# A change to a kernel

A Trainium2 kernel in raw Bass. Each change is traced through the code before it is run; then its result is given, and at the end why.

## The inputs

From the reference program:

~~~python
D_MODEL = 1024
BATCH = 1
SEQ = 1024
DEPTH = 1
DEC_BATCH = 1
DEC_SEQ = 64
PAST_LEN = 2048
CHUNK = 64
NH_A = 4
D_A = 1024
DH_A = D_A // NH_A
D_B = 1024
CONV_W = 31
D_FF = 2816
FFN_CONV_W = 3
EPS = 1e-6
SPLITS = [D_A, 2 * D_A, 3 * D_A, 4 * D_A, 4 * D_A + NH_A, 4 * D_A + 2 * NH_A, 4 * D_A + 2 * NH_A + 2 * D_B]
N_IN = 4 * D_A + 2 * NH_A + 2 * D_B + 2 * D_MODEL
kernel_name = 'mlstm_conformer_hybrid_stream'
_drawn_inputs = setup_inputs
def setup_inputs(seed: int = 0) -> dict:
    key = jax.random.key(seed)
    ks = jax.random.split(key, 32)
    nrm = jax.random.normal
    f32 = jnp.float32
    def gain(k, shape):
        return 1.0 + 0.05 * nrm(k, shape, f32)
    return {
        'x_prompt': nrm(ks[0], (BATCH, SEQ, D_MODEL), f32),
        'x_sample': nrm(ks[1], (DEC_BATCH, DEC_SEQ, D_MODEL), f32),
        'state_mlstm_C': 0.05 * nrm(ks[2], (DEPTH, DEC_BATCH, NH_A, DH_A, DH_A), f32),
        'state_mlstm_n': 0.1 * nrm(ks[3], (DEPTH, DEC_BATCH, NH_A, DH_A), f32),
        'state_mlstm_m': jax.random.uniform(ks[4], (DEPTH, DEC_BATCH, NH_A), f32, 0.0, 2.0),
        'cache_conv': 0.5 * nrm(ks[5], (DEPTH, DEC_BATCH, CONV_W - 1, D_B), f32),
        'cache_ffn_conv': nrm(ks[6], (DEPTH, DEC_BATCH, FFN_CONV_W - 1, 2 * D_FF), f32),
        'norm_mix_pre': gain(ks[7], (DEPTH, D_MODEL)),
        'norm_mix_post': gain(ks[8], (DEPTH, D_MODEL)),
        'norm_ffn_pre': gain(ks[9], (DEPTH, D_MODEL)),
        'norm_ffn_post': gain(ks[10], (DEPTH, D_MODEL)),
        'w_in': nrm(ks[11], (DEPTH, D_MODEL, N_IN), f32) * D_MODEL ** -0.5,
        'b_i': 0.1 * nrm(ks[12], (DEPTH, NH_A), f32),
        'b_f': jnp.linspace(3.0, 6.0, NH_A, dtype=f32)[None, :] + 0.1 * nrm(ks[13], (DEPTH, NH_A), f32),
        'mlstm_norm': gain(ks[14], (DEPTH, D_A)),
        'w_proj_a': nrm(ks[15], (DEPTH, D_A, D_MODEL), f32) * D_A ** -0.5,
        'conv_dw': nrm(ks[16], (DEPTH, CONV_W, D_B), f32) * CONV_W ** -0.5,
        'conv_b': 0.02 * nrm(ks[17], (DEPTH, D_B), f32),
        'conv_ln_g': gain(ks[18], (DEPTH, D_B)),
        'conv_ln_b': 0.02 * nrm(ks[19], (DEPTH, D_B), f32),
        'w_proj_b': nrm(ks[20], (DEPTH, D_B, D_MODEL), f32) * D_B ** -0.5,
        'b_proj_b': 0.02 * nrm(ks[21], (DEPTH, D_MODEL), f32),
        'b_merge': 0.1 * nrm(ks[22], (DEPTH, 2 * D_MODEL), f32),
        'w_out': nrm(ks[23], (DEPTH, D_MODEL, D_MODEL), f32) * D_MODEL ** -0.5,
        'w_up': nrm(ks[24], (DEPTH, D_MODEL, 2 * D_FF), f32) * D_MODEL ** -0.5,
        'ffn_dw': nrm(ks[25], (DEPTH, FFN_CONV_W, 2 * D_FF), f32) * FFN_CONV_W ** -0.5,
        'ffn_dw_b': 0.02 * nrm(ks[26], (DEPTH, 2 * D_FF), f32),
        'w_down': nrm(ks[27], (DEPTH, D_FF, D_MODEL), f32) * D_FF ** -0.5,
    }
def setup_inputs(seed=0):
    import zlib
    import numpy as np
    out = dict(_drawn_inputs(seed))
    spreads = {}
    factors = {'conv_ln_b': 4.615, 'ffn_dw_b': 3.501}
    for name, (base, spread) in spreads.items():
        noise = np.random.default_rng([zlib.crc32(name.encode()), seed]).standard_normal(out[name].shape)
        drawn = base * np.exp(spread * noise) if base else spread * noise
        out[name] = __import__('jax').numpy.asarray(drawn.astype(out[name].dtype))
    for name, factor in factors.items():
        out[name] = (out[name] * factor).astype(out[name].dtype)
    return out
~~~

## The kernel

This version passes the check below. Parts that the changes do not touch are left out, as marked.

~~~python
from contextlib import ExitStack
import concourse.bass as bass
from concourse import mybir
F32 = mybir.dt.float32
F32R = mybir.dt.float32r
ALU = mybir.AluOpType
ACT = mybir.ActivationFunctionType
P = 128
D = 1024
KB = D // P
SEQ, DEC = 1024, 64
S0 = SEQ
T = S0 + DEC
NC = 3
CH = 364
NH, DH = 4, 256
L = 128
NCHUNK = SEQ // L
NSTEP = NCHUNK + 1
VW = DH + 1
CW = 31
HALO = CW - 1
GS0 = HALO + SEQ + HALO
GW = GS0 + DEC
# ... lines 25 to 29 left out
PV = {n: KB * j for j, n in enumerate(("pre", "post", "fpre", "fpost", "mnorm", "convb", "lng", "lnb",
# ... lines 31 to 33 left out
NPAR = PFF + 4 * 2 * FB
PHALF = {n: KB * j for j, n in enumerate(("lng", "lnb", "bga", "bgb"))}
def wd(c):
    return min(CH, T - c * CH)
def cut(c, at=0):
    return slice(at + c * CH, at + c * CH + wd(c))
def in_tiles():
    def pair(k):
        return [("ua", k), ("ub", k)]
# ... lines 43 to 46 left out
    return (pair(0) + pair(1) + [("gate", 0)] + head(0, "kvq") + pair(2) + head(1, "k") + [("v", 2)] + pair(3)
            + [("v", 3)] + head(1, "q") + one("ga", 0, 1) + pair(4) + head(2, "kv") + pair(5) + head(2, "q")
            + one("ga", 1, 3) + pair(6) + head(3, "kv") + pair(7) + head(3, "q") + one("ga", 3, KB)
            + one("gb", 0, 2) + [("mu", 0)] + one("gb", 2, 6) + [("var", 0)] + one("gb", 6, KB) + one("o", 0, KB))
# ... lines 51 to 67 stand in the diff
    k, i = divmod(s - CONV0, CONV_SLOTS)
    return k, i * CW // CONV_SLOTS, (i + 1) * CW // CONV_SLOTS
PASS1 = {SLOT["gb", 2, 0] + 3 * k // 2: k for k in range(KB)}
PASS2 = {SLOT["gb", 6, 0] + 2 * k: k for k in range(KB)}
C_HI = (0, 2, 4, 12, 14, 6, 8, 10)
TANH_OUT = [t for t in IN_TILES if t[0] in ("ga", "gb", "o")]
FFG = ((0, 4), (4, 4), (8, 4), (12, 4), (16, 2))
TAIL_K = 18
TAILC = ((0, 424), (424, 424), (848, 240))
RING = 6
UBW = 2 + SEQ + 2 + DEC
# ... lines 79 to 92 left out
    kind, g, t = FFT[n]
# ... lines 94 to 97 left out
N_WO = 3
PB0, PA0, WO0 = N_IN, N_IN + KB, N_IN + 2 * KB
N_RING = WO0 + N_WO
# ... lines 101 to 124 left out
def up_banks():
    banks, held, wait = {}, {}, {}
    for i, g in enumerate(HEAD):
        banks[g] = i if i < 6 else i % 2
    others = [g for g in FF_ORDER[len(HEAD):] if FFT[g[0]][0] == "up"]
    for i, g in enumerate(others):
# ... lines 131 to 135 left out
                wait[g] = UB_AT[before[0], before[1] if before[1] < 2 else "tail"]
            held[banks[g]] = g
# ... lines 138 to 145 stand in the diff
    scr_c = nc.dram_tensor("scr_c", (KB, P, T), F32, kind="Internal").ap()
    scr_xc = nc.dram_tensor("scr_xc", (KB, P, T), F32, kind="Internal").ap()
# ... lines 148 to 157 left out
    at_rx, at_rz = base, base + 2 * KB * blk
    at_w = at_rz + 2 * KB * blk
    at_c = at_w + 6 * 4096
    class Room:
        def __init__(self, at):
            self.at = at
        def __call__(self, name, shape, dt=F32):
            n = 4
            for s in shape[1:]:
                n *= s
            t = nc.alloc_sbuf_tensor_at(name, shape, dt, offset=self.at)
            self.at += (n + 31) // 32 * 32
            assert self.at <= 229368, (name, self.at)
            return t
    rx = Room(at_rx)("rx", [P, 2 * KB, T], F32R)
    fx = Room(at_rx)("fx", [P, 2 * KB, T])
    rz = Room(at_rz)("rz", [P, 2 * KB, T], F32R)
    fz = Room(at_rz)("fz", [P, 2 * KB, T])
    room = Room(at_w)
    fraw, flo, fhi = [], [], []
# ... lines 178 to 181 left out
    room = Room(at_c)
    pars = room("pars", [P, NPAR])
    ident = room("ident", [P, P])
    ones = room("ones", [P, P])
# ... lines 186 to 190 left out
    eps = room("eps", [P, 1])
    gpar = room("gpar", [NH, 4])
    mouts = room("mouts", [NH, 2])
    drow = room("drow", [NH, 16])
# ... lines 195 to 201 stand in the diff
    r_f = room("r_f", [P, T])
    r_t = room("r_t", [P, T])
    row3 = room("row3", [P, T])
    g4 = room("g4", [P, T])
    room = Room(at_rz + 12 * blk)
    glub = [room(f"glub{s}", [P, GW]) for s in range(2)]
    cacc0 = room("cacc0", [P, AW])
    assert room.at <= at_w
    room = Room(at_rz + 12 * blk)
# ... lines 211 to 213 left out
    room = Room(at_s)
# ... lines 215 to 218 left out
    hn = [room(f"hn{s}", [P, VW]) for s in range(2)]
    zt = [room(f"zt{s}", [P, DH]) for s in range(2)]
# ... lines 221 to 227 stand in the diff
    early = 5
    assert at_s + early * blk <= room.at
    spl = [room(f"spl{s}", [P, T]) for s in range(2)]
    assert room.at <= at_s + KB * blk
    fa = Room(at_s)("fa", [P, KB, T])
    room = Room(at_s + KB * blk)
    csum = room("csum", [P, AW])
    stat = Room(at_s + KB * blk)("stat", [P, T])
    room = Room(at_s + KB * blk)
    oss = Room(room.at)("oss", [P, T])
# ... lines 238 to 240 left out
    room = Room(at_rx)
# ... lines 242 to 250 left out
    room = Room(at_rx)
    at_ub = room.at
    ub = [room(f"ub{s}", [P, UBW]) for s in range(2)]
# ... lines 254 to 257 left out
    assert room.at <= at_rz
    room = Room(at_ub)
    w3raw = room("w3raw", [P, 1024])
    w3hi = room("w3hi", [P, 1024], F32R)
    w3lo = Room(at_ub)("w3lo", [P, 1024], F32R)
    room = Room(at_rz)
    xz = room("xz", [P, KB, T])
    sqz = room("sqz", [P, KB, 424])
    with ExitStack() as ctx:
        ps = ctx.enter_context(nc.psum_tensor("ps", [P, 8 * 512], F32))
        def bank(b, a=0, n=512):
# ... lines 269 to 278 stand in the diff
        x_log = sem("x_log")
        x_r = sem("x_r")
        x32 = sem("x32")
        x_hi = sem("x_hi")
        x_lo = sem("x_lo")
# ... lines 284 to 288 left out
        t_free = sem("t_free")
# ... lines 290 to 387 left out
        @block.sync
        def _(sp):
# ... lines 390 to 427 stand in the diff
                if s >= CONV0 + CONV_SLOTS and (s - CONV0) % CONV_SLOTS == 0 and (s - CONV0) // CONV_SLOTS <= KB:
                    j = (s - CONV0) // CONV_SLOTS - 1
                    sp.wait_ge(conv_fin, j + 1)
                    sp.dma_start(conv_tail[0][:, j, :], glub[j % 2][:, SEQ:SEQ + HALO]).then_inc(tail_out[j % 2], 16)
# ... lines 432 to 438 stand in the diff
                    sp.wait_ge(t_free, EVAC_AT[s - 1])
                    sp.dma_start(scr_gate[name][m], spl[stored % 2][:, :]).then_inc(spl_out[stored % 2], 16)
# ... lines 441 to 555 left out
        def _(pool):
# ... lines 557 to 559 left out
            pool.memset(mask[:, :], 0.0).then_inc(const_set, 1)
            pool.memset(row3[0:NH, :], 1.0).then_inc(const_set, 1)
            for s in range(2):
                pool.memset(glub[s][:, 0:HALO], 0.0).then_inc(const_set, 1)
                pool.memset(vt[s][:, DH:VW], 1.0).then_inc(const_set, 1)
            pool.memset(g4[:, :], 0.0).then_inc(const_set, 1)
            pool.memset(drow[:, :], 0.0).then_inc(const_set, 1)
            pool.wait_ge(const_set, 11)
            pool.affine_select(out=ident[:, :], in_=ident[:, :], compare_op=ALU.not_equal, fill=1.0,
                               base=0, pattern=[[-1, P]], channel_multiplier=1).then_inc(const_set, 1)
            pool.affine_select(out=mask[:, :], in_=mask[:, :], compare_op=ALU.is_ge, fill=-1e30,
# ... lines 571 to 595 stand in the diff
                for j in range(NSTEP):
                    mm = pe.transpose(bank(5, 0, 1536)[:, j * P:(j + 1) * P], g4[:, step_cols(j)], ident[:, :])
                mm.then_inc(g4_t, 1)
            def scores(i):
                h, j = STEPS[i]
                q = qkv[h % 2]
                cols = step_cols(j)
                if i == 0:
                    pe.wait_ge(gt_set, 4)
                if j == 0:
                    pe.wait_ge(t_free, EVAC_AT[last_slot("q", 2 * h + 1)])
# ... lines 607 to 610 left out
                for b in range(4):
                    mm = pe.transpose(bank(2, b * P, P), q[:, b, cols], ident[:, :])
                mm.then_inc(kv_full, 1)
                for b in range(2):
                    mm = pe.matmul(bank(3, 0, L), q[:, b, cols], q[:, 4 + b, cols], start=(b == 0), stop=(b == 1))
                mm.then_inc(s_full, 1)
            def values(i):
                h, j = STEPS[i]
                p = i % 2
                cols = step_cols(j)
# ... lines 621 to 632 left out
                for b in range(2):
                    mm = pe.matmul(bank(6 + b, 0, VW), kw[p][:, b * P:(b + 1) * P], vt[p][:, :], start=True, stop=True)
                mm.then_inc(n_full, 1)
            def rows_out(i):
# ... lines 637 to 639 left out
                for b in range(2):
                    mm = pe.transpose(bank(3, 256 + b * L, L), zt[i % 2][:, b * P:(b + 1) * P], ident[:, :])
                mm.then_inc(z_full, 1)
            sum_x(0)
            tile = {}
# ... lines 645 to 651 stand in the diff
                    else:
                        pe.wait_ge(csq_set, KB)
                    if kind == "mu" and c == 2:
                        pe.matmul(b[:, 0:SEQ - 2 * CH], ones[:, :], csum[:, 2 * CH:SEQ], start=True, stop=True)
                        pe.matmul(b[:, SEQ - 2 * CH:T - 2 * CH], ones[:, :], csum[:, AS0:AW], start=True, stop=True)\
                            .then_inc(grp_done, 1)
                    else:
                        src = csum if kind == "mu" else csq
                        pe.matmul(b, ones[:, :], src[:, cut(c)], start=True, stop=True).then_inc(grp_done, 1)
                else:
                    n = tile.setdefault((kind, k), len(tile))
# ... lines 663 to 676 stand in the diff
                    rows_out(i)
                i = STEP_AT.get(s - 1)
# ... lines 679 to 683 left out
            pe.wait_ge(t_free, EVAC_AT[NS - 1])
# ... lines 685 to 687 left out
            for n in range(KB):
                pe.wait_ge(w_lo, PB0 + n + 1)
                for c in range(NC):
# ... lines 691 to 697 stand in the diff
                for c in range(NC):
                    i = 3 * n + c
                    if i >= 6:
                        pe.wait_ge(mix_step, i - 5)
# ... lines 702 to 708 stand in the diff
            def sum_x1(c):
                pe.wait_ge(x1sum, 2 * c + 2)
                pe.matmul(bank(7, 0, wd(c)), ones[:, :], fa[:, 0, cut(c)], start=True, stop=False)
                pe.matmul(bank(7, 0, wd(c)), ones[:, :], fa[:, 1, cut(c)], start=False, stop=True).then_inc(o_ms, 1)
            for i, (m, c) in enumerate(WO_ORDER):
# ... lines 714 to 717 left out
                if m < N_WO:
                    hi, lo = fhi[(WO0 + m) % 3], flo[(WO0 + m) % 3]
                    if c == 0:
                        pe.wait_ge(w_lo, WO0 + m + 1)
                else:
                    hi, lo = xhi[m - N_WO], xlo[m - N_WO]
                    if c == 0:
                        pe.wait_ge(wx_lo, m - N_WO + 1)
# ... lines 726 to 732 stand in the diff
                    sum_x1(0)
                if i == 16:
# ... lines 735 to 738 left out
            for n, i in FF_ORDER:
                kind, g, t = FFT[n]
                m, c = ff_groups(n)[i]
                if kind == "up":
# ... lines 743 to 749 left out
                    rows, halfway, at = None, None, 0
                    if n == 0 and c < 2:
                        pe.wait_ge(hn_lo, 2 * c + 2)
                    if n == 0 and c == 2:
                        rows = lambda k: (hn_lo, 5 + k // 4)
                    if (n, c) == (0, 0):
# ... lines 756 to 762 stand in the diff
                        pe.wait_ge(w_lo, N_RING + n + 1)
                    k0, nk = FFG[g]
# ... lines 765 to 770 left out
                    for k in range(nk):
                        at = ((m - t * (8 // nk)) * nk + k) * P
                        w = slice(at, at + P)
# ... lines 774 to 776 left out
                        mm = pe.matmul(b, flo[s][:, w], rgh[:, j, cut(c)], start=False, stop=(k == nk - 1))
# ... lines 778 to 780 left out
            def tail_group(c, m):
                at, width = TAILC[c]
# ... lines 783 to 785 left out
                hi, lo = (w3hi, w3lo) if t == 3 else (fhi[(N_RING + n0 + t) % 3], flo[(N_RING + n0 + t) % 3])
# ... lines 787 to 789 left out
                for k in range(4):
# ... lines 791 to 794 left out
                    mm = pe.matmul(b, lo[:, w], rgh[:, j, at:at + width], start=False, stop=(k == 3))
# ... lines 796 to 814 left out
            for k in range(5, KB):
                pe.wait_ge(fsq, 16 + k + 1)
                mm = pe.matmul(bank(0, 0, 240), ones[:, :], sqz[:, k, 0:240], start=False, stop=(k == KB - 1))
            mm.then_inc(fms, 1)
        @block.scalar
        def _(act):
            def whole(n):
                if n == N_RING + N_FF - 1:
                    act.wait_ge(w3_in, 16)
                    act.activation(w3hi[:, :], w3raw[:, :], ACT.Copy).then_inc(w_hi, 1)
                else:
# ... lines 826 to 861 stand in the diff
                act.activation(r_t[0:NH, :], r_t[0:NH, :], ACT.Exp, scale=-1.0).then_inc(gate_act, 1)
                act.wait_ge(gate_act, 2)
                act.activation(r_t[0:NH, :], r_t[0:NH, :], ACT.Ln, bias=1.0).then_inc(gate_act, 1)
            def scores(i):
# ... lines 866 to 870 left out
                act.activation(vt[p][:, 0:DH], bank(2, DH, DH), ACT.Copy).then_inc(kv_copied, 1)
# ... lines 872 to 888 left out
            def root(i):
                p = i % 2
                act.wait_ge(dsm, 4 * i + 4)
                act.activation(sm[p][:, 5:6], sm[p][:, 4:5], ACT.Ln, bias=eps[:, 0:1], scale=1.0 / DH).then_inc(vlog, 1)
                act.wait_ge(vlog, i + 1)
                act.activation(sm[p][:, 6:7], sm[p][:, 5:6], ACT.Exp, scale=-0.5).then_inc(rs_set, 1)
            def rows_out(i):
# ... lines 896 to 900 left out
                for b in range(2):
# ... lines 902 to 909 stand in the diff
                        if k >= 2:
                            act.wait_ge(conv_fin, k - 1)
# ... lines 912 to 923 stand in the diff
                        if before:
# ... lines 925 to 931 stand in the diff
                        .then_inc(t_free, 1)
                elif kind in ("q", "k", "v"):
# ... lines 934 to 937 left out
                    act.activation(qkv[h % 2][:, at, cut(c)], b, ACT.Copy, scale=DH ** -0.5 if kind == "k" else 1.0)\
                        .then_inc(t_free, 1)
                elif kind in ("ga", "gb", "o"):
                    i = TANH_OUT.index((kind, k))
# ... lines 942 to 947 left out
                    bias = 0.0
                    if kind != "o":
                        at = PHALF["b" + kind] + k
                        bias = halfs[:, at:at + 1]
                    act.activation(spl[i % 2][:, cut(c)], b, ACT.Tanh, bias=bias, scale=0.5).then_inc(t_free, 1)
                    if kind == "gb" and c == NC - 1:
                        act.wait_ge(t_free, EVAC_AT[s])
                        act.activation(spl[i % 2][:, :], spl[i % 2][:, :], ACT.Copy, bias=0.5, scale=0.5).then_inc(spl_set, 1)
                elif kind == "mu":
                    act.activation(stat[:, cut(c)], b, ACT.Copy, scale=1.0 / D).then_inc(t_free, 1)
                else:
                    if c == 0:
                        act.wait_ge(xc_set, KB)
                    act.activation(stat[:, cut(c)], b, ACT.Ln, bias=eps[:, 0:1], scale=1.0 / D).then_inc(t_free, 1)
# ... lines 962 to 983 stand in the diff
                    act.activation(g4[64:64 + NH, :], row3[0:NH, :], ACT.Exp, scale=-1.0).then_inc(gate_act, 1)
                    act.activation(g4[96:96 + NH, :], r_i[0:NH, :], ACT.Exp).then_inc(gate_act, 1)
# ... lines 986 to 1004 left out
                if j is not None:
                    at, hi = PHALF["lng"] + j, C_HI[j]
                    act.wait_ge(nt_set, j + 1)
                    act.activation(fz[:, hi, :], fz[:, hi + 1, :], ACT.Tanh, bias=halfs[:, at + KB:at + KB + 1],
                                   scale=halfs[:, at:at + 1]).then_inc(nth, 1)
                    act.wait_ge(nth, 2 * j + 1)
                    act.activation(fz[:, hi + 1, :], fz[:, hi + 1, :], ACT.Identity, bias=halfs[:, at + KB:at + KB + 1],
                                   scale=halfs[:, at:at + 1]).then_inc(nth, 1)
# ... lines 1013 to 1046 left out
            for i, (m, c) in enumerate(WO_ORDER):
# ... lines 1048 to 1051 left out
                act.activation(fa[:, m, cut(c)], bank(i % 6, 0, wd(c)), ACT.Copy,
                               scale=pars[:, PV["post"] + m:PV["post"] + m + 1]).then_inc(o_set, 1)
# ... lines 1054 to 1131 left out
            for c, (at, w) in enumerate(TAILC):
                for m in range(KB):
# ... lines 1134 to 1136 left out
                    act.activation(sqz[:, m, 0:w], fa[:, m, at:at + w], ACT.Square).then_inc(fsq, 1)
            last_r(2)
        @block.vector
        def _(dve):
            def rest(n):
# ... lines 1142 to 1181 stand in the diff
                dve.wait_ge(gate_dve, 1)
                dve.tensor_tensor_scan(r_t[0:NH, :], row3[0:NH, :], r_f[0:NH, :], 0.0, ALU.mult, ALU.add)\
                    .then_inc(gate_dve, 1)
                dve.wait_ge(gate_dve, 2)
                dve.tensor_tensor_scan(row3[0:NH, 0:S0], r_f[0:NH, 0:S0], r_i[0:NH, 0:S0], 0.0, ALU.add, ALU.max)\
                    .then_inc(gate_dve, 1)
                dve.tensor_tensor_scan(row3[0:NH, S0:T], r_f[0:NH, S0:T], r_i[0:NH, S0:T], gpar[:, 2:3],
                                       ALU.add, ALU.max).then_inc(gate_dve, 1)
# ... lines 1190 to 1239 left out
            def values(i):
                h, j = STEPS[i]
                p = i % 2
                if j:
                    n1 = sum(1 for x in STEPS[:i + 1] if x[1])
# ... lines 1245 to 1306 left out
            def add_sum(k):
                dve.wait_ge(conv_fin, k + 1)
                if k:
                    dve.wait_ge(csum_set, k)
                    dve.tensor_tensor(csum[:, :], csum[:, :], cacc[k % 2][:, :], ALU.add).then_inc(csum_set, 1)
                else:
                    dve.tensor_copy(csum[:, :], cacc[0][:, :]).then_inc(csum_set, 1)
            def add_square(j):
                dve.wait_ge(csq_sq, j + 1)
                if j:
                    dve.wait_ge(csq_set, j)
                    dve.tensor_tensor(csq[:, :], csq[:, :], csqt[:, :], ALU.add).then_inc(csq_set, 1)
                else:
# ... lines 1320 to 1344 stand in the diff
                    taps(*todo)
                    if todo[2] == CW:
                        add_sum(todo[0])
                j = PASS1.get(s)
                if j is not None:
                    if j == 0:
                        dve.wait_ge(t_free, EVAC_AT[last_slot("mu", 0)])
                    dve.wait_ge(cs_in[j % 2], 16 * (j // 2 + 1))
                    dve.tensor_tensor(cs[j % 2][:, :], cs[j % 2][:, :], stat[:, :], ALU.subtract).then_inc(xc_set, 1)
# ... lines 1354 to 1370 left out
                if j is not None:
                    dve.wait_ge(nth, 2 * j + 2)
                    hi = C_HI[j]
# ... lines 1374 to 1400 left out
            def mixed(n, c):
# ... lines 1402 to 1410 left out
                dve.tensor_tensor(rz[:, KB + n, cut(c)], mix, rz[:, n, cut(c)].bitcast(F32), ALU.subtract)\
                    .then_inc(mixlo, 1)
            for n in range(KB):
                mixed(n, 0)
                rest(PA0 + n + 1)
                mixed(n, 1), mixed(n, 2)
            rest(PA0 + KB + 1), rest(PA0 + KB + 2)
            for m in range(N_WO, KB):
                dve.wait_ge(wx_hi, m - N_WO + 1)
                dve.tensor_tensor(xlo[m - N_WO][:, :], xraw[m - N_WO][:, :], xhi[m - N_WO][:, :].bitcast(F32), ALU.subtract)\
                    .then_inc(wx_lo, 1)
            def residual(c):
                dve.wait_ge(o_r, 2 * c + 1)
                dve.wait_ge(x_in[c], 32)
                for h in range(2):
                    f = fa[:, 4 * h:4 * h + 4, cut(c)]
                    xh = xc[c % 2][:, 4 * h:4 * h + 4, 0:wd(c)]
                    dve.tensor_tensor(f, f, ra[:, 0:wd(c)].unsqueeze(1).broadcast_to([P, 4, wd(c)]), ALU.mult)\
                        .then_inc(o_scaled, 1)
                    dve.wait_ge(o_scaled, 2 * c + h + 1)
                    dve.tensor_tensor(xh, xh, f, ALU.add).then_inc(x1_set, 1)
            def fold_x1(c):
                dve.wait_ge(x1sq, 2 * c + 2)
                dve.tensor_tensor(fa[:, 0:4, cut(c)], fa[:, 0:4, cut(c)], fa[:, 4:8, cut(c)], ALU.add).then_inc(x1sum, 1)
                dve.wait_ge(x1sum, 2 * c + 1)
                dve.tensor_tensor(fa[:, 0:2, cut(c)], fa[:, 0:2, cut(c)], fa[:, 2:4, cut(c)], ALU.add).then_inc(x1sum, 1)
# ... lines 1437 to 1574 left out
    at = 4 * D
# ... lines 1576 to 1579 left out
    ua, ub, ga, gb = (tiles(w_in[:, at + j * D:at + (j + 1) * D]) for j in range(4))
    pa, pb, wo = tiles(g["w_proj_a"]), tiles(g["w_proj_b"]), tiles(g["w_out"])
    up = tiles(g["w_up"])
    of = {"ua": ua, "ub": ub, "gate": [tiles(gates)[0]], "q": q, "k": k, "v": v, "ga": ga, "gb": gb, "o": o}
# ... lines 1584 to 1588 left out
    for kind, j, t in FFT:
# ... lines 1590 to 1600 left out
    par = np.zeros((P, NPAR), np.float32)
# ... lines 1602 to 1616 left out
    conv_halo = g["cache_conv"][0].reshape(HALO, KB, P).transpose(2, 1, 0).reshape(P, KB * HALO)
# ... lines 1618 to 1623 left out
        args.append(nc.dram_tensor(name, a.shape, F32, kind="ExternalInput").ap())
    for name, shape in (("y_out", (P, KB, T)), ("c_out", (2, P, NH, 2, VW)),
                        ("m_out", (NH, 2)), ("conv_tail", (2, P, KB, HALO)), ("ffn_tail", (P, 8 * FB))):
        args.append(nc.dram_tensor(name, shape, F32, kind="ExternalOutput").ap())
# ... lines 1628 to 1639 left out
~~~

## The check

Each version is built for the chip and then run in the instruction-level simulator with its race detector on. The run must end, and the outputs must be finite and agree with the reference within bounds. A version can fail by a data race, a semaphore race, a deadlock, NaN or inf, wrong values, a read of memory that it has not written, or a refusal by the build. The simulator fills memory that was never written with NaN and refuses most reads of bytes that still belong to an earlier tile.

## Change 1, to the kernel above

~~~diff
--- before.py
+++ after.py
@@ -51,17 +51,30 @@
 IN_TILES = in_tiles()
 IN_W = [t for t in IN_TILES if t[0] not in ("mu", "var")]
 N_IN = len(IN_W)
-SLOTS = [(t, c) for c in range(NC) for t in IN_TILES[:3]] + [(t, c) for t in IN_TILES[3:] for c in range(NC)]
+START = IN_TILES[:3]
+XN = 4
+XW = T // XN
+SLOTS = [(t, c) for c in range(XN) for t in START] + [(t, c) for t in IN_TILES[3:] for c in range(NC)]
 NS = len(SLOTS)
 SLOT = {(kind, k, c): s for s, ((kind, k), c) in enumerate(SLOTS)}
 def last_slot(kind, k):
-    return SLOT[kind, k, NC - 1]
+    return SLOT[kind, k, (XN if (kind, k) in START else NC) - 1]
+def xcut(c):
+    return slice(c * XW, (c + 1) * XW)
+def cols_of(s):
+    t, c = SLOTS[s]
+    return xcut(c) if t in START else cut(c)
+def width(s):
+    return cols_of(s).stop - cols_of(s).start
+def is_last(s):
+    t, c = SLOTS[s]
+    return c == (XN if t in START else NC) - 1
 STEPS = [(h, j) for h in range(NH) for j in range(NSTEP)]
-STEP0 = 34
+STEP0 = 37
 STEP_AT = {STEP0 + 4 * i: i for i in range(len(STEPS))}
 def step_cols(j):
     return slice(j * L, (j + 1) * L) if j < NCHUNK else slice(T - L, T)
-CONV0, CONV_SLOTS = 8, 18
+CONV0, CONV_SLOTS = 11, 18
 def taps_at(s):
     if not CONV0 <= s < CONV0 + CONV_SLOTS * KB:
         return None
@@ -138,8 +151,8 @@
     return banks, wait
 UP_BANK, UP_WAIT = up_banks()
 EVAC_AT, evacs = [], 0
-for (kind_, k_), c_ in SLOTS:
-    evacs += 2 if kind_ == "gate" or (kind_ == "ua" and c_ == 2) else 1
+for s_, ((kind_, k_), c_) in enumerate(SLOTS):
+    evacs += 2 if kind_ == "gate" or (kind_ == "ua" and is_last(s_)) else 1
     EVAC_AT.append(evacs)
 def build(nc, x, wts, par, gate_par, c_in, conv_halo, ffn_halo, y_out, c_out, m_out,
           conv_tail, ffn_tail):
@@ -195,7 +208,7 @@
     fhalo = room("fhalo", [P, 4 * FB])
     chalo = room("chalo", [P, KB * HALO])
     at_s = room.at
-    xsq = [Room(at_rz + s * 4 * KB * CH)(f"xsq{s}", [P, KB, CH]) for s in range(2)]
+    xsq = [Room(at_rz + s * 4 * KB * XW)(f"xsq{s}", [P, KB, XW]) for s in range(2)]
     qkv = [Room(at_rz + s * 6 * blk)(f"qkv{s}", [P, 6, T]) for s in range(2)]
     room = Room(at_rz + 6 * blk)
     r_i = room("r_i", [P, T])
@@ -221,7 +234,7 @@
     zs = [room(f"zs{s}", [P, 2, L]) for s in range(2)]
     sm = [room(f"sm{s}", [P, 8]) for s in range(2)]
     nb = room("nb", [P, T])
-    rst = [Room(room.at + 1472 * c)(f"rst{c}", [P, CH]) for c in range(NC)]
+    rst = [Room(room.at + 4 * XW * c)(f"rst{c}", [P, XW]) for c in range(XN)]
     cacc = [cacc0, room("cacc1", [P, AW])]
     early = (room.at - at_s) // blk
     assert early >= 5
@@ -269,10 +282,11 @@
             return ps[:, b * 512 + a:b * 512 + a + n]
         def sem(name):
             return ctx.enter_context(nc.semaphore(name))
+        par_in = sem("par_in")
         const_in = sem("const_in")
         const_set = sem("const_set")
         half_set = sem("half_set")
-        x_in = [sem(f"x_in{i}") for i in range(2 * NC)]
+        x_in = [sem(f"x_in{i}") for i in range(4 + XN - 2)]
         xsq_set = sem("xsq_set")
         xsum = sem("xsum")
         x_ms = sem("x_ms")
@@ -390,38 +404,40 @@
             def weights(n):
                 at = n if n < N_RING else n + KB - N_WO
                 sp.dma_start(fraw[n % 3][:, :], wts[at]).then_inc(w_in[n % 3], 16)
-            def load_x(c, h):
-                rows = slice(KB + 4 * h, KB + 4 * h + 4)
-                sp.dma_start(fx[:, rows, cut(c)], x[:, 4 * h:4 * h + 4, cut(c)]).then_inc(x_in[2 * c + h], 16)
-            load_x(0, 0), load_x(0, 1)
+            def load_x(c):
+                for h in range(2):
+                    rows = slice(KB + 4 * h, KB + 4 * h + 4)
+                    sp.dma_start(fx[:, rows, xcut(c)], x[:, 4 * h:4 * h + 4, xcut(c)]).then_inc(x_in[2 * c + h if c < 2 else c + 2], 16)
+            load_x(0)
             weights(0)
-            sp.dma_start(pars[:, :], par).then_inc(const_in, 16)
+            sp.dma_start(pars[:, :], par).then_inc(par_in, 16)
+            weights(1)
+            load_x(1)
+            weights(2)
+            sp.dma_start(chalo[:, :], conv_halo).then_inc(const_in, 16)
             sp.dma_start(gpar[:, :], gate_par).then_inc(const_in, 16)
-            weights(1)
-            load_x(1, 0), load_x(1, 1)
-            weights(2)
-            load_x(2, 0), load_x(2, 1)
-            sp.dma_start(chalo[:, :], conv_halo).then_inc(const_in, 16)
             sp.dma_start(fhalo[:, :], ffn_halo).then_inc(const_in, 16)
+            load_x(2)
+            load_x(3)
             tile = 0
             stored = 0
             for s, ((kind, k), c) in enumerate(SLOTS):
-                if c == NC - 1 and kind not in ("mu", "var"):
+                if is_last(s) and kind not in ("mu", "var"):
                     sp.wait_ge(grp_done, s + 1)
                     weights(tile + 3)
                     tile += 1
-                if s == 21:
+                if s == 24:
                     sp.wait_ge(neg_set, 2)
                     sp.dma_start(scr_neg, r_f[0:NH, :]).then_inc(neg_out, 16)
                     sp.wait_ge(gate_dve, 12)
                     sp.dma_start(m_out, mouts[:, :]).then_inc(m_sto, 16)
-                if s == 24:
+                if s == 27:
                     sp.wait_ge(drow_set, 2)
                     sp.dma_start(scr_dec, drow[:, :]).then_inc(dec_out, 16)
                     sp.wait_ge(neg_out, 16)
                     sp.dma_start(nb[:, :], scr_neg[0].partition_broadcast(P)).then_inc(nb_in, 16)
                     sp.dma_start(cb[1][:, :, :], c_in[:, 0]).then_inc(cb_in, 16)
-                if s == 26:
+                if s == 29:
                     sp.wait_ge(dec_out, 16)
                     for h in range(NH):
                         sp.dma_start(decs[:, h, :], scr_dec[h].partition_broadcast(P)).then_inc(decs_in, 16)
@@ -432,7 +448,7 @@
                     sp.dma_start(conv_tail[1][:, j, :], glub[j % 2][:, GW - HALO:GW]).then_inc(tail_out[j % 2], 16)
                     sp.dma_start(scr_c[j][:, 0:SEQ], cacc[j % 2][:, 0:SEQ]).then_inc(c_sto[j % 2], 16)
                     sp.dma_start(scr_c[j][:, SEQ:T], cacc[j % 2][:, AS0:AW]).then_inc(c_sto[j % 2], 16)
-                if s and SLOTS[s - 1][1] == NC - 1 and SLOTS[s - 1][0] in TANH_OUT:
+                if s and is_last(s - 1) and SLOTS[s - 1][0] in TANH_OUT:
                     name, m = SLOTS[s - 1][0]
                     if name == "gb":
                         sp.wait_ge(spl_set, m + 1)
@@ -571,25 +587,30 @@
                                base=0, pattern=[[1, L]], channel_multiplier=-1).then_inc(const_set, 1)
             pool.memset(row3[0:NH, 0:SEQ:L], 0.0).then_inc(const_set, 1)
             pool.memset(row3[0:NH, S0:S0 + 1], 0.0).then_inc(const_set, 1)
+            for c in range(1, XN):
+                q = xsq[c % 2]
+                pool.wait_ge(xsq_set, 2 * c + 1)
+                pool.tensor_tensor(q[:, 0:4, :], q[:, 0:4, :], q[:, 4:8, :], ALU.add).then_inc(xsum, 1)
+                pool.wait_ge(xsum, 2 * c + 2)
+                pool.tensor_tensor(q[:, 0:2, :], q[:, 0:2, :], q[:, 2:4, :], ALU.add).then_inc(xsum, 1)
         @block.tensor
         def _(pe):
-            def product(b, hi, lo, rows, src, c, at=0, halfway=None, his=range(KB), los=range(KB, 2 * KB)):
+            def product(b, hi, lo, rows, src, cols, at=0, halfway=None, his=range(KB), los=range(KB, 2 * KB)):
                 for k in range(KB):
                     w = slice(k * P, (k + 1) * P)
                     if rows is not None:
                         pe.wait_ge(*rows(k))
-                    pe.matmul(b, hi[:, w], src[:, his[k], cut(c)], start=(k == 0), stop=False)
-                    pe.matmul(b, hi[:, w], src[:, los[k], cut(c)], start=False, stop=False)
-                    mm = pe.matmul(b, lo[:, w], src[:, his[k], cut(c)], start=False, stop=(k == KB - 1))
+                    pe.matmul(b, hi[:, w], src[:, his[k], cols], start=(k == 0), stop=False)
+                    pe.matmul(b, hi[:, w], src[:, los[k], cols], start=False, stop=False)
+                    mm = pe.matmul(b, lo[:, w], src[:, his[k], cols], start=False, stop=(k == KB - 1))
                     if halfway is not None and k == at:
                         halfway()
                 mm.then_inc(grp_done, 1)
             pe.wait_ge(const_set, 15)
             def sum_x(c):
-                pe.wait_ge(xsum, 2 * c + 2)
-                pe.matmul(bank(2 + c, 0, wd(c)), ones[:, :], xsq[c % 2][:, 0, 0:wd(c)], start=True, stop=False)
-                pe.matmul(bank(2 + c, 0, wd(c)), ones[:, :], xsq[c % 2][:, 1, 0:wd(c)], start=False, stop=True)\
-                    .then_inc(x_ms, 1)
+                pe.wait_ge(xsum, 2 * c + 3)
+                pe.matmul(bank(2 + c, 0, XW), ones[:, :], xsq[c % 2][:, 0, :], start=True, stop=False)
+                pe.matmul(bank(2 + c, 0, XW), ones[:, :], xsq[c % 2][:, 1, :], start=False, stop=True).then_inc(x_ms, 1)
             def gate_turn():
                 pe.wait_ge(gate_act, 6)
                 pe.wait_ge(gate_dve, 12)
@@ -645,7 +666,7 @@
             for s, ((kind, k), c) in enumerate(SLOTS):
                 if s >= 2:
                     pe.wait_ge(t_free, EVAC_AT[s - 2])
-                b = bank(s % 2, 0, wd(c))
+                b = bank(s % 2, 0, width(s))
                 if kind == "mu" or kind == "var":
                     if kind == "mu":
                         pe.wait_ge(csum_set, KB)
@@ -663,14 +684,16 @@
                     if c == 0:
                         pe.wait_ge(w_lo, n + 1)
                     rows, halfway = None, None
-                    if s < 9 and s % 3 == 0:
+                    if (kind, k) == START[0]:
                         rows = lambda j: (x_lo, 2 * c + 1 + j // 4)
-                    if s == 1:
-                        halfway = lambda: sum_x(1)
-                    if s == 4:
+                    if s == 3:
                         halfway = lambda: sum_x(2)
-                    product(b, fhi[n % 3], flo[n % 3], rows, rx, c, 3, halfway)
-                if s == 25:
+                    if s == 5:
+                        halfway = lambda: sum_x(3)
+                    product(b, fhi[n % 3], flo[n % 3], rows, rx, cols_of(s), 3, halfway)
+                    if s == 0:
+                        sum_x(1)
+                if s == 28:
                     gate_turn()
                 i = STEP_AT.get(s - 3)
                 if i is not None:
@@ -691,7 +714,7 @@
                     i = 3 * n + c
                     if i >= 6:
                         pe.wait_ge(mb_set, i - 5)
-                    product(bank(i % 6, 0, wd(c)), fhi[(PB0 + n) % 3], flo[(PB0 + n) % 3], None, rz, c,
+                    product(bank(i % 6, 0, wd(c)), fhi[(PB0 + n) % 3], flo[(PB0 + n) % 3], None, rz, cut(c),
                             his=C_HI, los=[k + 1 for k in C_HI])
             for n in range(KB):
                 pe.wait_ge(w_lo, PA0 + n + 1)
@@ -702,7 +725,7 @@
                     else:
                         pe.wait_ge(mb_set, 3 * KB - 5 + i)
                     rows = (lambda k: (zlo, k + 1)) if n == 0 and c == 0 else None
-                    product(bank(i % 6, 0, wd(c)), fhi[(PA0 + n) % 3], flo[(PA0 + n) % 3], rows, rx, c)
+                    product(bank(i % 6, 0, wd(c)), fhi[(PA0 + n) % 3], flo[(PA0 + n) % 3], rows, rx, cut(c))
             def sum_o(c):
                 pe.wait_ge(oss_set, (11, 16, 24)[c])
                 pe.matmul(bank(6, 0, wd(c)), ones[:, :], oss[:, cut(c)], start=True, stop=True).then_inc(o_ms, 1)
@@ -726,7 +749,7 @@
                 rows = (lambda k: (mixlo, 3 * k + c + 1)) if i in (0, 2) else None
                 if (m, c) == (0, 2):
                     pe.wait_ge(mixlo, 3 * KB)
-                product(bank(i % 6, 0, wd(c)), hi, lo, rows, rz, c)
+                product(bank(i % 6, 0, wd(c)), hi, lo, rows, rz, cut(c))
                 if i == 11:
                     sum_o(0)
                 if i == 14:
@@ -756,7 +779,7 @@
                         halfway, at = lambda: sum_o(2), 3
                     if (n, c) == (1, 1):
                         halfway, at = lambda: sum_x1(2), 5
-                    product(bank(UP_BANK[n, i], 0, wd(c)), fhi[s], flo[s], rows, rz, c, at, halfway)
+                    product(bank(UP_BANK[n, i], 0, wd(c)), fhi[s], flo[s], rows, rz, cut(c), at, halfway)
                 else:
                     s = (N_RING + n) % 3
                     if i == 0:
@@ -826,36 +849,33 @@
                     act.wait_ge(w_in[n % 3], 16 * (n // 3 + 1))
                     act.activation(fhi[n % 3][:, :], fraw[n % 3][:, :], ACT.Copy).then_inc(w_hi, 1)
             act.preload_act_table_set("natural_log_exp_and_others")
-            def x_squares(c):
-                for h in range(2):
-                    rows = slice(KB + 4 * h, KB + 4 * h + 4)
+            def x_squares(c, h):
+                if c < 2:
                     act.wait_ge(x_in[2 * c + h], 16)
-                    if c == 2:
-                        act.wait_ge(x_ms, 1)
-                    act.activation(xsq[c % 2][:, 4 * h:4 * h + 4, 0:wd(c)], fx[:, rows, cut(c)], ACT.Square)\
-                        .then_inc(xsq_set, 1)
+                else:
+                    act.wait_ge(x_in[c + 2], 32)
+                if c >= 2:
+                    act.wait_ge(x_ms, c - 1)
+                act.activation(xsq[c % 2][:, 4 * h:4 * h + 4, :], fx[:, KB + 4 * h:KB + 4 * h + 4, xcut(c)], ACT.Square)\
+                    .then_inc(xsq_set, 1)
             def x_root(c):
                 act.wait_ge(x_ms, c + 1)
-                act.activation(rst[c][:, 0:wd(c)], bank(2 + c, 0, wd(c)), ACT.Ln, bias=eps[:, 0:1], scale=1.0 / D)\
-                    .then_inc(x_log, 1)
+                act.activation(rst[c][:, :], bank(2 + c, 0, XW), ACT.Ln, bias=eps[:, 0:1], scale=1.0 / D).then_inc(x_log, 1)
                 act.wait_ge(x_log, c + 1)
-                act.activation(rst[c][:, 0:wd(c)], rst[c][:, 0:wd(c)], ACT.Exp, scale=-0.5).then_inc(x_r, 1)
-            def x_whole(c):
-                for h in range(2):
-                    act.wait_ge(x32, KB * c + 4 * h + 4)
-                    act.activation(rx[:, 4 * h:4 * h + 4, cut(c)], fx[:, KB + 4 * h:KB + 4 * h + 4, cut(c)], ACT.Copy)\
-                        .then_inc(x_hi, 1)
+                act.activation(rst[c][:, :], rst[c][:, :], ACT.Exp, scale=-0.5).then_inc(x_r, 1)
+            def x_whole(c, h):
+                act.wait_ge(x32, KB * c + 4 * h + 4)
+                act.activation(rx[:, 4 * h:4 * h + 4, xcut(c)], fx[:, KB + 4 * h:KB + 4 * h + 4, xcut(c)], ACT.Copy)\
+                    .then_inc(x_hi, 1)
+            x_squares(0, 0)
+            whole(0), whole(1)
             act.wait_ge(const_set, 15)
-            x_squares(0)
-            whole(0)
             x_root(0)
-            x_squares(1)
-            x_whole(0)
-            whole(1)
-            x_root(1)
+            x_squares(1, 0)
+            x_whole(0, 0)
+            x_squares(1, 1)
+            x_whole(0, 1)
             whole(2)
-            x_squares(2)
-            x_whole(1)
             def gate_rows():
                 act.activation(r_t[0:NH, :], r_f[0:NH, :], ACT.Abs).then_inc(gate_act, 1)
                 act.wait_ge(gate_act, 1)
@@ -902,8 +922,9 @@
                     act.activation(zs[p][:, b, :], bank(3, 256 + b * L, L), ACT.Copy,
                                    scale=mnq[:, 2 * h + b:2 * h + b + 1]).then_inc(zs_set, 1)
             def evac(s, kind, k, c):
-                b = bank(s % 2, 0, wd(c))
+                b = bank(s % 2, 0, width(s))
                 act.wait_ge(grp_done, s + 1)
+                here = cols_of(s)
                 if kind == "ua":
                     g = glub[k % 2]
                     if c == 0:
@@ -912,12 +933,11 @@
                             act.wait_ge(tail_out[k % 2], 32 * (k // 2))
                         act.activation(g[:, GS0 - HALO:GS0], chalo[:, k * HALO:(k + 1) * HALO], ACT.Copy)\
                             .then_inc(halo_set, 1)
-                    if c < 2:
-                        act.activation(g[:, cut(c, HALO)], b, ACT.Copy, scale=0.5).then_inc(t_free, 1)
-                    else:
-                        act.activation(g[:, HALO + 2 * CH:HALO + SEQ], b[:, 0:SEQ - 2 * CH], ACT.Copy, scale=0.5)\
-                            .then_inc(t_free, 1)
-                        act.activation(g[:, GS0:GW], b[:, SEQ - 2 * CH:wd(2)], ACT.Copy, scale=0.5).then_inc(t_free, 1)
+                    n1 = min(here.stop, SEQ) - here.start
+                    act.activation(g[:, HALO + here.start:HALO + here.start + n1], b[:, 0:n1], ACT.Copy, scale=0.5)\
+                        .then_inc(t_free, 1)
+                    if is_last(s):
+                        act.activation(g[:, GS0:GW], b[:, n1:n1 + DEC], ACT.Copy, scale=0.5).then_inc(t_free, 1)
                 elif kind == "ub":
                     if c == 0:
                         before = [x for x in TANH_OUT if SLOT[x[0], x[1], 0] < s]
@@ -925,7 +945,7 @@
                             act.wait_ge(spl_out[0], 16 * ((len(before) + 1) // 2))
                         if k:
                             act.wait_ge(glu_set, 2 * k)
-                    act.activation(spl[0][:, cut(c)], b, ACT.Tanh, scale=0.5).then_inc(t_free, 1)
+                    act.activation(spl[0][:, here], b, ACT.Tanh, scale=0.5).then_inc(t_free, 1)
                 elif kind == "gate":
                     act.activation(r_i[0:NH, cut(c)], b[0:NH, :], ACT.Identity, bias=gpar[:, 0:1]).then_inc(t_free, 1)
                     act.activation(r_f[0:NH, cut(c)], b[32:32 + NH, :], ACT.Identity, bias=gpar[:, 1:2])\
@@ -962,22 +982,33 @@
                     act.wait_ge(t_free, EVAC_AT[s])
                     act.activation(stat[:, cut(c)], stat[:, cut(c)], ACT.Exp, scale=-0.5).then_inc(stat_set, 1)
             act.wait_ge(half_set, 5)
-            act.wait_ge(const_in, 64)
+            act.wait_ge(const_in, 48)
             n = 0
             for s, ((kind, k), c) in enumerate(SLOTS):
-                evac(s, kind, k, c)
-                if s == 2:
+                if s == 3:
                     x_root(2)
                 if s == 4:
-                    x_whole(2)
-                if c == NC - 1 and kind not in ("mu", "var"):
+                    x_whole(2, 0), x_whole(2, 1)
+                if s == 5:
+                    x_root(3)
+                if s == 7:
+                    x_whole(3, 0), x_whole(3, 1)
+                evac(s, kind, k, c)
+                if s == 0:
+                    x_root(1)
+                    x_squares(2, 0), x_squares(2, 1)
+                if s == 1:
+                    x_whole(1, 0), x_whole(1, 1)
+                if s == 2:
+                    x_squares(3, 0), x_squares(3, 1)
+                if is_last(s) and kind not in ("mu", "var"):
                     if n + 2 >= 3:
                         whole(n + 2)
                     n += 1
                 if (kind, c) == ("gate", NC - 1):
                     act.wait_ge(t_free, EVAC_AT[s])
                     gate_rows()
-                if s == 19:
+                if s == 22:
                     act.wait_ge(gate_dve, 10)
                     act.wait_ge(neg_set, 1)
                     act.activation(g4[32:32 + NH, :], r_t[0:NH, :], ACT.Exp).then_inc(gate_act, 1)
@@ -1142,40 +1173,40 @@
                 dve.wait_ge(w_hi, n + 1)
                 raw, hi, lo = (w3raw, w3hi, w3lo) if n == N_RING + N_FF - 1 else (fraw[n % 3], fhi[n % 3], flo[n % 3])
                 dve.tensor_tensor(lo[:, :], raw[:, :], hi[:, :].bitcast(F32), ALU.subtract).then_inc(w_lo, 1)
-            def x_fold(c):
-                dve.wait_ge(xsq_set, 2 * c + 2)
-                q = xsq[c % 2]
-                dve.tensor_tensor(q[:, 0:4, 0:wd(c)], q[:, 0:4, 0:wd(c)], q[:, 4:8, 0:wd(c)], ALU.add).then_inc(xsum, 1)
-                dve.wait_ge(xsum, 2 * c + 1)
-                dve.tensor_tensor(q[:, 0:2, 0:wd(c)], q[:, 0:2, 0:wd(c)], q[:, 2:4, 0:wd(c)], ALU.add).then_inc(xsum, 1)
             def x_norm(c):
                 dve.wait_ge(x_r, c + 1)
                 for k in range(KB):
-                    xk = fx[:, KB + k, cut(c)]
-                    dve.scalar_tensor_tensor(xk, xk, pars[:, PV["pre"] + k:PV["pre"] + k + 1], rst[c][:, 0:wd(c)],
+                    xk = fx[:, KB + k, xcut(c)]
+                    dve.scalar_tensor_tensor(xk, xk, pars[:, PV["pre"] + k:PV["pre"] + k + 1], rst[c][:, :],
                                              ALU.mult, ALU.mult).then_inc(x32, 1)
             def x_rest(c):
                 for h in range(2):
                     dve.wait_ge(x_hi, 2 * c + h + 1)
                     rows = slice(KB + 4 * h, KB + 4 * h + 4)
-                    dve.tensor_tensor(rx[:, rows, cut(c)], fx[:, rows, cut(c)],
-                                      rx[:, 4 * h:4 * h + 4, cut(c)].bitcast(F32), ALU.subtract).then_inc(x_lo, 1)
-            x_fold(0)
-            dve.wait_ge(const_in, 64)
-            dve.wait_ge(const_set, 15)
+                    dve.tensor_tensor(rx[:, rows, xcut(c)], fx[:, rows, xcut(c)],
+                                      rx[:, 4 * h:4 * h + 4, xcut(c)].bitcast(F32), ALU.subtract).then_inc(x_lo, 1)
+            q = xsq[0]
+            dve.wait_ge(x_in[1], 16)
+            dve.tensor_tensor(q[:, 4:8, :], fx[:, KB + 4:KB + 8, xcut(0)], fx[:, KB + 4:KB + 8, xcut(0)], ALU.mult)\
+                .then_inc(xsum, 1)
+            dve.wait_ge(xsum, 1)
+            dve.wait_ge(xsq_set, 1)
+            dve.tensor_tensor(q[:, 0:4, :], q[:, 0:4, :], q[:, 4:8, :], ALU.add).then_inc(xsum, 1)
+            dve.wait_ge(xsum, 2)
+            dve.tensor_tensor(q[:, 0:2, :], q[:, 0:2, :], q[:, 2:4, :], ALU.add).then_inc(xsum, 1)
+            dve.wait_ge(par_in, 16)
             for j, name in enumerate(("lng", "lnb", "bga", "bgb")):
                 dve.tensor_scalar(halfs[:, KB * j:KB * j + KB], pars[:, PV[name]:PV[name] + KB], 0.5, None, ALU.mult)\
                     .then_inc(half_set, 1)
             dve.tensor_scalar(mnq[:, :], pars[:, PV["mnorm"]:PV["mnorm"] + KB], 0.25, None, ALU.mult).then_inc(half_set, 1)
             rest(0)
             x_norm(0), x_rest(0)
-            x_fold(1)
-            rest(1)
+            rest(1), rest(2)
             x_norm(1), x_rest(1)
-            rest(2)
-            x_fold(2)
             x_norm(2), x_rest(2)
+            x_norm(3), x_rest(3)
             def gate_scans():
+                dve.wait_ge(const_in, 48)
                 dve.wait_ge(gate_act, 3)
                 dve.scalar_tensor_tensor(r_f[0:NH, :], r_f[0:NH, :], 0.0, r_t[0:NH, :], ALU.min, ALU.subtract)\
                     .then_inc(gate_dve, 1)
@@ -1320,25 +1351,25 @@
                     dve.tensor_copy(csq[:, :], csqt[:, :]).then_inc(csq_set, 1)
             n = 0
             for s, ((kind, k), c) in enumerate(SLOTS):
-                if s == 16:
+                if s == 19:
                     gate_scans()
-                if s == 17:
+                if s == 20:
                     gate_exponents()
-                if s == 23:
+                if s == 26:
                     dve.wait_ge(gate_act, 6)
                     dve.tensor_copy(drow[:, 0:NCHUNK], g4[32:32 + NH, L - 1:SEQ:L]).then_inc(drow_set, 1)
                     dve.tensor_copy(drow[:, NCHUNK:NSTEP], g4[32:32 + NH, T - 1:T]).then_inc(drow_set, 1)
-                if s == 29:
+                if s == 32:
                     gate_columns()
                 i = STEP_AT.get(s)
                 if i is not None:
                     exponents(i)
                     scores(i)
-                if s and SLOTS[s - 1][1] == NC - 1 and SLOTS[s - 1][0][0] not in ("mu", "var"):
+                if s and is_last(s - 1) and SLOTS[s - 1][0][0] not in ("mu", "var"):
                     if n + 2 >= 3:
                         rest(n + 2)
                     n += 1
-                if s and SLOTS[s - 1][1] == NC - 1 and SLOTS[s - 1][0][0] == "ub":
+                if s and is_last(s - 1) and SLOTS[s - 1][0][0] == "ub":
                     gated(SLOTS[s - 1][0][1])
                 todo = taps_at(s)
                 if todo is not None:
~~~

### Trace

1. The hunks in order:
 - Slots: `START` = ua0, ub0, ua1 runs in four 272-column pieces; `STEP0` 34→37, `CONV0` 8→11.
 - `EVAC_AT` counts two for the last ua piece.
 - `xsq` shrinks to width 272. `rst` becomes four buffers.
 - Semaphores: new `par_in`; `x_in` has 4+4-2 = 6.
 - SP: loads reordered, `const_in` now three DMAs, slot constants +3.
 - Pool: a new fold loop on `xsq[1..3 %2]`, counting `xsum`.
 - PE: `product` takes columns; `sum_x` uses banks 2..5 and new positions.
 - ACT: squares, roots and wholes moved; `evac` uses `cols_of`.
 - DVE: half of piece 0's squares and its fold, new order, `const_set` wait removed, constants +3.

2. Slot numbering. s=0,1,2 are ua0, ub0, ua1 piece 0; 3..5 piece 1; 6..8 piece 2; 9..11 piece 3. Then ub1 is 12..14 and gate 15..17. The old start used 9 slots, now 12, so everything later moves by 3. The constants 21,24,26,25,19,16,17,23,29 all became 3 more. 4*272 = 1088 = T, so the columns are covered once.

3. Does `xsum` count correctly across two engines? DVE adds 1, 2, 3 for piece 0, and `sum_x(0)` waits 3. ACT's `xsq_set` counts: (0,0)→1, (1,0)→2, (1,1)→3, (2,*)→4,5, (3,*)→6,7. Pool waits 2c+1 = 3, 5, 7; its adds give 4,5 / 6,7 / 8,9; its inner waits 2c+2 = 4, 6, 8; PE waits 2c+3 = 5, 7, 9. Could a Pool increment meet a DVE wait? Pool's first needs `xsq_set` 3, which ACT gives after `x_root(0)`, which waits `x_ms` 1, which needs `xsum` 3. No overlap of increments is possible.

4. Who may still read `xsq` when it is rewritten? `x_squares(2)` writes `xsq[0]` after `x_ms` ≥ 1 (`c - 1`), so `sum_x(0)` has read it. `x_squares(3)` writes `xsq[1]` after `x_ms` ≥ 2, after `sum_x(1)`. The two halves for piece 0 go to rows 0:4 (ACT) and 4:8 (DVE), and DVE waits `xsum` 1 and `xsq_set` 1 before adding. The Pool adds are SBUF-only and both inputs lie on the same partitions, so each core reads only what it wrote itself, and a wait stands between the two adds.

5. Address of `xsq`: 2*4*8*272 = 17408 bytes from `at_rz`, below the former 23296, and below 6 blocks where `r_i` starts if blk is one row of T (its line is left out). `qkv[0]` overlays it, first written by an evacuation at slot 18 or later, after `grp_done` 19; `sum_x(3)` is in PE slot 5, earlier in PE's program order.

6. The inputs' semaphores. Pieces 0 and 1 use `x_in[0..3]`, each waited at 16. Pieces 2 and 3 put both halves on `x_in[4]`, `x_in[5]`, and ACT waits 32, the full count of both, so a partial count cannot pass.

7. Deadlock test, ACT against PE. The prologue needs `x_in`, `w_in`, `x_ms` 1, `x32` 4 and 8; DVE reaches `x_norm(0)` after `rest(0)` (`w_hi` 1, given by `whole(0)` before `x_root(0)`). `rest(2)` needs `w_hi` 3, from `whole(2)`, after `x_whole(0, 1)`; that only needs `x_norm(0)`.
 - s=0: evac, then `x_root(1)` needs `sum_x(1)`, which PE issues after slot 0 with `xsum` 5. Met.
 - s=1: `x_whole(1, *)` needs `x32` 12 and 16 from `x_norm(1)`, `x_r` 2. Met.
 - s=3: `x_root(2)` stands before evac(3). `sum_x(2)` is halfway in PE slot 3, which needs `t_free` of slot 1 and `x_lo` 3. Both precede. `xsum` 7 needs `xsq_set` 5, given after evac(0).
 - s=5: `x_root(3)` before evac(5) needs `sum_x(3)` in PE slot 5, which needs `t_free` of slot 3, already evacuated. `xsum` 9 needs `xsq_set` 7, given after evac(2).
 - s=6: PE waits `x_lo` 5, from `x_whole(2, 0)` at s=4. PE slot 9 waits `x_lo` 7 and 8, from `x_whole(3)` at s=7, before evac(7). No cycle.

8. Does piece data reach PE whole? The `rows` wait is 2c+1+j//4, so slot 9 ends at `x_lo` 8. Slots 12 onward read `cut(c)` across pieces, after that wait. Slots 1 and 2 share piece 0, covered by slot 0's waits.

9. PSUM. `sum_x(3)` writes bank 5, 272 columns. `gate_turn` also writes banks 5 to 7, at PE s=28, after `gate_act` 6; ACT issues those after `x_root(3)`. The halfway sums lie in banks 4 and 5, product groups in 0 and 1, so no `first_mm` clears an open group.

10. Evacuation of ua. Piece 3: start 816, `n1` = 1024-816 = 208, second copy b[208:272], 64 columns. A later ua with c=2: `n1` = 296, then b[296:360]. Two increments only when `is_last`, matching `EVAC_AT`. The wait for the halo needs `const_in` 48, which the ACT block has before the loop.

11. Removed waits. DVE no longer waits `const_set` 15. Its reads after that of Pool-written bytes (`row3` in the scans among them) come after `x_r` 1, and ACT waits `const_set` 15 before `x_root(0)`: ordered. `pars` is read by DVE after `par_in` 16, and by ACT after `half_set` 5, which DVE raises later. `gpar` is read by DVE after `const_in` 48. ACT's Square and Copy now run before `const_set`, but they read only DMA data and no `eps`. Any left-out wait on `const_in` cannot be seen.

12. `rst`. Four buffers at 1088-byte spacing end at 4352 bytes, earlier 4400, still under `cacc1`'s start, and `spl` is allocated after `cacc1`. With `CONV0` = 11 and 18 slots per block, `cacc1` is written from slot 29, long after `x_norm(3)`, on the same DVE with many waits between.

13. Weights. SP loads 3, 4, 5 at s=9, 10, 11. `whole(3)` follows evac(10), after PE finished ua0's last slot 9 on `fhi[0]`; `whole(4)` follows evac(11), after slot 10. DVE `rest(3)` at s=11 waits `w_hi` 4. `gated(0)` is at s=11, then the taps begin at `CONV0` = 11, the same relation as 8 and 8. Its body is left out.

14. Weighing. No fault appears. The riskiest new access is Pool's fold over `xsq` counting on the semaphore that DVE also counts, closed by `act.wait_ge(x_ms, c + 1)` in `x_root(0)` before the squares of piece 1. Left over are left-out lines that may hold an old slot number or count. The forecast is a pass.

Verdict before the run: it passes the check (chance of passing: 87 in 100).

### Result

The version passed the check. It also gave the right result on a Trainium2 chip.

## Why change 1 passed

A near version failed with a semaphore race:

~~~text
SemaphoreRace: SP (I-169) increments semaphore 104:x_in0 from 16 to 32 and is not ordered after Activation (I-13724)'s wait for it >= 16, which can be met by SP (I-158) (incremented it to 16) and also by this update: on hardware the wait may pass after either.
~~~

From that version to this one:

~~~diff
--- before.py
+++ after.py
@@ -287,5 +287,5 @@
         const_set = sem("const_set")
         half_set = sem("half_set")
-        x_in = [sem(f"x_in{i}") for i in range(4)]
+        x_in = [sem(f"x_in{i}") for i in range(4 + XN - 2)]
         xsq_set = sem("xsq_set")
         xsum = sem("xsum")
@@ -408,5 +408,5 @@
                 for h in range(2):
                     rows = slice(KB + 4 * h, KB + 4 * h + 4)
-                    sp.dma_start(fx[:, rows, xcut(c)], x[:, 4 * h:4 * h + 4, xcut(c)]).then_inc(x_in[2 * (c % 2) + h], 16)
+                    sp.dma_start(fx[:, rows, xcut(c)], x[:, 4 * h:4 * h + 4, xcut(c)]).then_inc(x_in[2 * c + h if c < 2 else c + 2], 16)
             load_x(0)
             weights(0)
@@ -851,5 +851,8 @@
             act.preload_act_table_set("natural_log_exp_and_others")
             def x_squares(c, h):
-                act.wait_ge(x_in[2 * (c % 2) + h], 16 * (c // 2 + 1))
+                if c < 2:
+                    act.wait_ge(x_in[2 * c + h], 16)
+                else:
+                    act.wait_ge(x_in[c + 2], 32)
                 if c >= 2:
                     act.wait_ge(x_ms, c - 1)
@@ -1450,5 +1453,5 @@
             def residual(c):
                 dve.wait_ge(o_r, 2 * c + 1)
-                dve.wait_ge(x_in[c], 48)
+                dve.wait_ge(x_in[c], 32)
                 for h in range(2):
                     f = fa[:, 4 * h:4 * h + 4, cut(c)]
~~~

The easiest place to break was the semaphores of the four pieces of x. SP issues `load_x(0)` to `load_x(3)` with no wait on ACT between them, so several loads can be in flight.

The near version used `x_in[2 * (c % 2) + h]`. Piece 2 then raised `x_in0` from 16 to 32 while ACT's wait for 16, meant for piece 0, might be pending. The message names that case: SP (I-158) raised it to 16, SP (I-169) raised it again, and the wait may pass after either.

The passing version uses `x_in[2 * c + h if c < 2 else c + 2]`. Each half of pieces 0 and 1 has its own semaphore in this phase, waited at 16. The halves of pieces 2 and 3 share `x_in[4]` and `x_in[5]`, but `act.wait_ge(x_in[c + 2], 32)` asks for the full sum of the pair, which no partial count meets.

The rule comes from the message, and the Trainium skill's page on DMA agrees: two DMAs in flight on one semaphore can fill each other's count. `residual` keeps `x_in[c]` at 32, one load above the start's 16. The SP lines that issue that load are left out.

The trace in hindsight. The forecast was right. Step 6 decided it with "the full count of both", but did not mention that `residual` waits on `x_in[c]` again at 32; step 14 ranked Pool's fold as riskiest instead.

Step 12, "still under `cacc1`'s start", is false: the `rst` buffers do not advance `room.at`, so `rst[0]` and `cacc1` start at the same byte. Time separates them, as that step then says (slot 29). `spl` is safe because `cacc1` holds at least 1088 columns, 4352 bytes.

Step 4, "each core reads only what it wrote itself", fails for Pool's first add, which reads ACT's squares; `pool.wait_ge(xsq_set, 2 * c + 1)` covers it.

Steps 5 and 13 leaned on left-out lines; the pass found no fault there.

To carry over. When a load is cut into more pieces, list for each completion semaphore every DMA that may be in flight on it, and check that each wait has a semaphore of its own, asks for the full sum of them, or leaves uncounted only increments that are ordered after the wait or after the increments it counts.
